# A change to a kernel

A Trainium2 kernel in Tile. Each change is traced through the code before it is run; then its result is given, and at the end why.

## The inputs

From the reference program:

~~~python
D_MODEL = 1024
BATCH = 1
SEQ = 1024
DEPTH = 1
D_A = 2 * D_MODEL
CHUNK = 128
G_A = D_A // 128
N_HEADS_B = 8
HEAD_DIM_B = 128
D_B = N_HEADS_B * HEAD_DIM_B
PATTERNS = ((128, 1), (512, 4), (2048, 16))
N_SIDE = 64
BLK = 64
NEG = -1e30
EPS = 1e-6
SPLIT_WIDTHS = (D_A, D_A, D_A, D_B, D_B, D_B, D_B, D_MODEL, D_MODEL)
N_IN = sum(SPLIT_WIDTHS)
SPLIT_OFFS = tuple(int(o) for o in np.cumsum(SPLIT_WIDTHS)[:-1])
kernel_name = "hybrid_gmlp_dilated_attn_encoder"
_first_inputs = setup_inputs
_narrow_inputs = setup_inputs
_drawn_inputs = setup_inputs
def setup_inputs(seed: int = 0) -> dict:
    key = jax.random.key(seed)
    ks = jax.random.split(key, 14)
    f32 = jnp.float32
    nrm = lambda k, shape, scale: jax.random.normal(k, shape, f32) * scale
    return {
        "x": jax.random.normal(ks[0], (BATCH, SEQ, D_MODEL), f32),
        "w_in": nrm(ks[1], (DEPTH, D_MODEL, N_IN), D_MODEL ** -0.5),
        "b_gate": nrm(ks[2], (DEPTH, 2 * D_MODEL), 0.02),
        "g_pre": 1.0 + nrm(ks[3], (DEPTH, D_MODEL), 0.02),
        "g_post": 1.0 + nrm(ks[4], (DEPTH, D_MODEL), 0.02),
        "sgu_ln_g": 1.0 + nrm(ks[5], (DEPTH, D_A), 0.02),
        "sgu_ln_b": nrm(ks[6], (DEPTH, D_A), 0.02),
        "w_spatial": nrm(ks[7], (DEPTH, G_A, CHUNK, CHUNK), CHUNK ** -0.5),
        "b_spatial": 1.0 + nrm(ks[8], (DEPTH, G_A, CHUNK), 0.1),
        "w_proj_a": nrm(ks[9], (DEPTH, D_A, D_MODEL), D_A ** -0.5),
        "w_proj_b": nrm(ks[10], (DEPTH, D_B, D_MODEL), D_B ** -0.5),
        "w_out": nrm(ks[11], (DEPTH, D_MODEL, D_MODEL), D_MODEL ** -0.5),
    }
def setup_inputs(seed=0):
    import zlib
    import numpy as np
    out = dict(_first_inputs(seed))
    spreads = {}
    factors = {}
    for name, (base, spread) in spreads.items():
        noise = np.random.default_rng([zlib.crc32(name.encode()), seed]).standard_normal(out[name].shape)
        drawn = base * np.exp(spread * noise) if base else spread * noise
        out[name] = __import__('jax').numpy.asarray(drawn.astype(out[name].dtype))
    for name, factor in factors.items():
        out[name] = (out[name] * factor).astype(out[name].dtype)
    return out
def setup_inputs(seed=0):
    out = dict(_narrow_inputs(seed))
    wider = {'b_gate': 11.25, 'g_post': 4.57, 'sgu_ln_g': 6.56, 'sgu_ln_b': 6.38}
    for name, times in wider.items():
        mean = out[name].mean()
        out[name] = (mean + times * (out[name] - mean)).astype(out[name].dtype)
    return out
def setup_inputs(seed=0):
    import zlib
    import numpy as np
    out = dict(_drawn_inputs(seed))
    spreads = {}
    factors = {}
    for name, (base, spread) in spreads.items():
        noise = np.random.default_rng([zlib.crc32(name.encode()), seed]).standard_normal(out[name].shape)
        drawn = base * np.exp(spread * noise) if base else spread * noise
        out[name] = __import__('jax').numpy.asarray(drawn.astype(out[name].dtype))
    for name, factor in factors.items():
        out[name] = (out[name] * factor).astype(out[name].dtype)
    return out
~~~

## The kernel

This version passes the check below. Parts that the changes do not touch are left out, as marked.

~~~python
import math
from contextlib import ExitStack
import concourse.bass as bass
import concourse.tile as tile
from concourse import mybir
from concourse._compat import with_exitstack
from concourse.masks import make_identity
F32 = mybir.dt.float32
F32R = mybir.dt.float32r
BF16 = mybir.dt.bfloat16
AF = mybir.ActivationFunctionType
ALU = mybir.AluOpType
AX = mybir.AxisListType
PSUM = bass.MemoryType.PSUM
DRAM = bass.MemoryType.DRAM
P = 128
D = 1024
S = 1024
DA = 2048
DB = 1024
H = 8
E = 128
G = 16
KT = D // P
OFF_U, OFF_V, OFF_Z = 0, DA, 2 * DA
OFF_Q, OFF_K, OFF_VB, OFF_ZB = 3 * DA, 3 * DA + DB, 3 * DA + 2 * DB, 3 * DA + 3 * DB
OFF_GA, OFF_GB = 3 * DA + 4 * DB, 3 * DA + 4 * DB + D
EPS = 1e-6
NEG = -1e30
SCALE = E ** -0.5
# ... lines 31 to 50 left out
):
# ... lines 52 to 55 left out
    const = ctx.enter_context(tc.tile_pool(name="const", bufs=1))
    hpool = ctx.enter_context(tc.tile_pool(name="hpool", bufs=1))
    wpool = ctx.enter_context(tc.tile_pool(name="wpool", bufs=1))
    dram = ctx.enter_context(tc.tile_pool(name="dram", bufs=1, space=DRAM))
    psum = ctx.enter_context(tc.tile_pool(name="psum", bufs=1, space=PSUM))
    BUFS = {"mm": 2, "sc": 3, "tp": 1, "pv": 2}
    def bank(tag, name):
        return psum.tile([P, 512], F32, tag=tag, bufs=BUFS[tag], name=name)
    def banks(tags, name):
        return [bank(t, f"{name}_{i}") for i, t in enumerate(tags.split())]
    def f32(t):
        return t.bitcast(F32)
    ident = const.tile([P, P], F32, name="ident")
    make_identity(nc, ident)
    eps = const.tile([P, 1], F32, name="eps")
    nc.vector.memset(eps, EPS)
    mhalf = const.tile([P, 1], F32, name="mhalf")
    nc.vector.memset(mhalf, -0.5)
    half = const.tile([P, 1], F32, name="half")
    nc.vector.memset(half, 0.5)
    bg_half = const.tile([P, 16], F32, name="bg_half")
    lng = const.tile([P, G], F32, name="lng")
    mean = const.tile([P, 8, 2], F32, name="mean")
    rstd = const.tile([P, 8], F32, name="rstd")
    WB = 8
    def operand(src, name, low=nc.gpsimd):
        shape = list(src.shape)
        hi = wpool.tile(shape, F32R, tag="wh", bufs=WB, name=f"wh_{name}")
        nc.scalar.activation(hi, src, AF.Copy)
        lo = wpool.tile(shape, F32R, tag="wl", bufs=WB, name=f"wl_{name}")
        low.tensor_tensor(lo, src, f32(hi), ALU.subtract)
        return hi, lo
    def raw_tile(src, name, pool=None):
        raw = (pool or wpool).tile(list(src.shape), F32, tag="wr", bufs=2 if pool else 3, name=f"wr_{name}")
        nc.sync.dma_start(raw, src)
        return raw
    def cols_block(w, c0, k0, name):
        raw = raw_tile(w[k0 * P:(k0 + KT) * P, c0:c0 + P].rearrange("(k p) n -> p k n", p=P), name)
        res = []
        for g in range(2):
            hi, lo = operand(raw[:, 4 * g:4 * g + 4, :], f"{name}_{g}")
            res += [(hi[:, k, :], lo[:, k, :]) for k in range(4)]
        return res
    def row_pair(w, c0, k, name, lows=(nc.gpsimd, nc.gpsimd)):
        raw = raw_tile(w[k * P:(k + 2) * P, c0:c0 + 512].rearrange("(k p) n -> p k n", p=P), f"{name}_{k}")
        return [operand(raw[:, i, :], f"{name}_{k + i}", lows[i]) for i in range(2)]
    def rows_block(w, c0, name):
        return [g for k in range(0, KT, 2) for g in row_pair(w, c0, k, name)]
    def weight_sum(first, second, op, name):
        if second is None:
            return first
        s = wpool.tile(list(first.shape), F32, tag="ws", bufs=2, name=f"ws_{name}")
        nc.vector.tensor_tensor(s, first, second, op)
        return s
    def take(steps, n=None):
        while n is None or n > 0:
            if next(steps, steps) is steps:
                break
            if n is not None:
                n -= 1
    def rows_product(pss, lhss, rhs, before={}):
        for k, (rh, rl) in enumerate(rhs):
            if k in before:
                before[k]()
            for ps, lhs in zip(pss, lhss):
                nc.tensor.matmul(ps, lhs[k][0], rh, start=(k == 0), stop=False)
                nc.tensor.matmul(ps, lhs[k][0], rl, start=False, stop=False)
                nc.tensor.matmul(ps, lhs[k][1], rh, start=False, stop=(k == KT - 1))
    def split(hi, lo, src, low=nc.vector):
        nc.scalar.activation(hi, src, AF.Copy)
        low.tensor_tensor(lo, src, f32(hi), ALU.subtract)
    def power(dst, src, scale):
        nc.vector.tensor_scalar(dst, src, scale, eps[:dst.shape[0]], op0=ALU.mult, op1=ALU.add)
        nc.gpsimd.tensor_tensor(dst, dst, mhalf, ALU.pow)
    def quarter(j, b, name):
        return tuple(hpool.tile([P, 4, 512], F32R, tag=f"r{j}{b}{s}", name=f"{name}{j}{b}{s}") for s in "hl")
    def chunk_of(t, c):
        b, i = divmod(c, 4)
        return [tuple(t[k // 4][b][s][:, k % 4, i * P:(i + 1) * P] for s in range(2)) for k in range(KT)]
    def hi_lo(name, shape):
        return [dram.tile(shape, F32, name=f"{name}_{s}") for s in "hl"]
    v_hi, v_lo = hi_lo("vb", [S, DB])
    o_d = dram.tile([H, P, S], F32, name="o_d")
    t4_d = hi_lo("t4", [P, 4, 512])
    q_d = dram.tile([H, P, S], F32, name="q_d")
    k_d = dram.tile([H, P, 2, 4, 256], F32, name="k_d")
    z_d = dram.tile([H, P, S], F32, name="z_d")
    th_d = dram.tile([16, P, S], F32, name="th_d")
    v_d = dram.tile([S, DA], F32, name="v_d")
    y_d = dram.tile([G, P, S], F32, name="y_d")
    ma_d = dram.tile([KT, P, S], F32, name="ma_d")
    ws_d = dram.tile([4, P, 4, 2, P], F32, name="ws_d")
    wo_d = hi_lo("wo", [2, KT, P, 512])
    wsb_d = dram.tile([4, P, 4, P], F32, name="wsb_d")
    hT = [[quarter(j, b, "hT") for b in range(2)] for j in range(2)]
    sums_pool = tc.tile_pool(name="sums", bufs=1)
    smp = sums_pool.__enter__()
    R = {n: tuple(smp.tile([P, 4, 512], F32R, name=f"{n}{s}") for s in "hl") for n in ("t1", "t2", "t3")}
    R["r11"], R["r21"], R["r22"] = hT[0][0], hT[1][0], hT[1][1]
    with tc.tile_pool(name="start", bufs=1) as sp:
        ORDER = [0, 4, 1, 5, 2, 6, 3, 7]
        xts, stored = {}, []
        def scratch(tag, name):
            return wpool.tile([P, 512], F32, tag=tag, bufs=2, name=name) if tag == "th" else \
                sp.tile([P, 512], F32, tag=tag, name=name)
        def load_tile():
            c = ORDER[len(xts)]
            xts[c] = sp.tile([P, D], F32, tag="xt", bufs=6, name=f"xt{c}")
            nc.sync.dma_start(xts[c], x_t[c])
        load_tile()
        gpre = sp.tile([P, D], F32, name="gpre")
        nc.scalar.dma_start(gpre, g_pre.to_broadcast([P, D]))
        idle = wpool.tile([P, 512], BF16, tag="th", bufs=2, name="idle")
        nc.vector.memset(idle, 0.0)
        pt = bank("tp", "warm")
        for _ in range(14):
            nc.tensor.matmul(pt, idle[:, :P], idle, start=True, stop=True)
        def transposed(hl, i, src, name):
            pt = bank("pv", name)
            for k in range(4):
                nc.tensor.transpose(pt[:, k * P:(k + 1) * P], src[:, k * P:(k + 1) * P], ident)
            split(*[t[:, :, i * P:(i + 1) * P] for t in hl], pt.rearrange("p (k n) -> p k n", k=4))
        def norm_tile(c, load=1):
            b, i = divmod(c, 4)
            for _ in range(load):
                load_tile()
            xt = xts[c]
            ss = sp.tile([P, 2], F32, tag="ss", bufs=2, name=f"ss{c}")
            sq = bank("tp", f"sqx{c}")
            for j in range(2):
                nc.scalar.activation(sq, xt[:, 512 * j:512 * (j + 1)], AF.Square, accum_out=ss[:, j:j + 1])
            nc.vector.tensor_tensor(ss[:, 0:1], ss[:, 0:1], ss[:, 1:2], ALU.add)
            power(ss[:, 1:2], ss[:, 0:1], 1.0 / D)
            for j in range(2):
                xs = xt[:, 512 * j:512 * (j + 1)]
                nc.vector.scalar_tensor_tensor(xs, xs, ss[:, 1:2], gpre[:, 512 * j:512 * (j + 1)], op0=ALU.mult,
                                               op1=ALU.mult)
                transposed(hT[j][b], i, xs, f"xT{c}{j}")
        def v_out(c, cb, ps):
            vh = wpool.tile([P, 512], F32R, tag="ws", bufs=2, name=f"vh{cb}{c}")
            vl = sp.tile([P, 512], F32R, tag="vl", bufs=2, name=f"vl{cb}{c}")
            split(vh, vl, ps)
            for t, d in ((vh, v_hi), (vl, v_lo)):
                stored.append(nc.sync.dma_start(d[c * P:(c + 1) * P, 512 * cb:512 * (cb + 1)], f32(t)))
        def sum_tile(i):
            x = {(j, b): xts[4 * b + i][:, 512 * j:512 * (j + 1)] for j in range(2) for b in range(2)}
            t1, t2, t3, t4 = [scratch(t, f"{n}f{i}") for n, t in (("t1", "th"), ("t2", "sa"), ("t3", "sb"), ("t4", "sc"))]
            for n, t, first, second, op, eng in (("t3", t3, x[1, 1], x[0, 1], ALU.subtract, nc.vector),
                                                 ("t1", t1, x[0, 1], x[0, 0], ALU.subtract, nc.gpsimd),
                                                 ("t2", t2, t3, x[0, 0], ALU.add, nc.vector),
                                                 ("t4", t4, x[1, 0], t2, ALU.subtract, nc.gpsimd)):
                eng.tensor_tensor(t, first, second, op)
                if n in R:
                    transposed(R[n], i, t, f"{n}T{i}")
                else:
                    hl = [sp.tile([P, 4, P], F32R, tag=f"ss{q}", name=f"{n}{q}{i}") for q in "hl"]
                    transposed(hl, 0, t, f"{n}T{i}")
                    for t_, d in zip(hl, t4_d):
                        stored.append(nc.sync.dma_start(d[:, :, i * P:(i + 1) * P], f32(t_)))
        col = sp.tile([P, 1], F32, name="col")
        nc.vector.memset(col, 1.0)
        def spatial_weights(q):
# ... lines 218 to 227 left out
            hl = [sp.tile([P, 4, P], F32R, tag=f"ss{s}", name=f"wt{s}{q}") for s in "hl"]
            split(*hl, wf.rearrange("p (g n) -> p g n", g=4))
            for s in range(2):
                nc.sync.dma_start(ws_d[q][:, :, s, :], f32(hl[s]))
# ... lines 232 to 235 left out
            for g in range(4):
                gs = slice(g * P, (g + 1) * P)
                nc.tensor.matmul(pb[:, gs], shift[0:2, gs], rowsum[0:2, gs], start=True, stop=True)
            wb = wpool.tile([P, 512], F32, tag="ws", bufs=2, name=f"wb{q}")
# ... lines 240 to 242 left out
        rows = sp.tile([32, P], F32, name="rows")
        nc.scalar.dma_start(rows[0:16, :], b_gate.rearrange("o (k p) -> (o k) p", p=P))
        nc.scalar.dma_start(rows[16:32, :], ln_g.rearrange("o (k p) -> (o k) p", p=P))
        wv = []
        for k in range(0, KT, 2):
            if k == 2:
                norm_tile(4, 0)
# ... lines 250 to 256 left out
        for cb, cs, tags, ahead in ((0, (0, 4), "mm mm", {2: norm(1), 5: norm(5)}),
                                    (0, (1, 5), "sc sc", {0: norm(2), 2: sums(0), 3: norm(6), 5: sums(1), 6: norm(3), 7: norm(7, 0)}),
                                    (0, (2, 6, 3, 7), "sc tp mm mm", {3: sums(2)}),
                                    (1, (0, 4, 1, 5), "sc sc sc tp", {3: sums(3)}),
                                    (1, (2, 6, 3, 7), "mm mm sc sc", {})):
# ... lines 262 to 273 left out
    for t, src in zip(R["t4"], t4_d):
        with tc.issue_after(stored[-1].ins):
            nc.sync.dma_start(f32(t), src)
    STEPS = [("p1", (0, 0), "r11"), ("p6", "s2", "t2"), ("p2", (0, 1), "r21"), ("p7", "s3", "t3"),
             ("p5", "s1", "t1"), ("p4", (1, 1), "t4"), ("p3", "s4", "r22")]
    with tc.tile_pool(name="proj", bufs=1) as ap:
        def ctile(name):
            return ap.tile([P, 512], F32, tag="c", bufs=10, name=name)
        def weight_operands(quart, name, early=(wpool, "ws")):
            kept = {}
            def sum_of(n):
                if n not in kept:
                    x, y, op = {"s1": (lambda: quart((1, 0)), lambda: quart((1, 1)), ALU.add),
                                "s2": (lambda: sum_of("s1"), lambda: quart((0, 0)), ALU.subtract),
                                "s3": (lambda: quart((0, 0)), lambda: quart((1, 0)), ALU.subtract),
                                "s4": (lambda: quart((0, 1)), lambda: sum_of("s2"), ALU.subtract)}[n]
                    first, second = x(), y()
                    pool, tag = early if n in ("s1", "s2") else (ap, "s")
                    s = kept[n] = pool.tile(list(first.shape), F32, tag=tag, bufs=2, name=f"ws_{name}{n}")
                    nc.vector.tensor_tensor(s, first, second, op)
                return kept[n]
            return lambda n: sum_of(n) if isinstance(n, str) else quart(n)
        def seven(name, units, product_of, use):
            acc, u2, u3 = {}, {}, {}
            for n, weights, rn in STEPS:
# ... lines 299 to 319 left out
                yield
        def features(w, c0, name, use, pool=ap):
            raw = [raw_tile(w[4 * j * P:4 * (j + 1) * P, c0:c0 + 256].rearrange("(k p) n -> p k n", p=P),
                            f"{name}{j}", pool if j else None) for j in range(2)]
            weights_of = weight_operands(lambda ij: raw[ij[1]][:, :, ij[0] * P:(ij[0] + 1) * P], name)
            def product_of(n, weights, r, pss, first):
                lh, ll = operand(weights_of(weights), name + n)
                for k in range(4):
                    nc.tensor.matmul(pss[0], lh[:, k, :], r[0][:, k, :], start=(first and k == 0), stop=False,
                                     skip_group_check=True)
                    nc.tensor.matmul(pss[0], lh[:, k, :], r[1][:, k, :], start=False, stop=False,
                                     skip_group_check=True)
                    nc.tensor.matmul(pss[0], ll[:, k, :], r[0][:, k, :], start=False, stop=(k == 3),
                                     skip_group_check=True)
# ... lines 334 to 339 left out
            def product_of(n, weights, r, pss, first):
                for q in range(2):
                    wh, wl = operand(weights_of[q](weights), f"{name}{n}{q}")
                    for c in range(4):
                        dst = pss[c // 2][:, 256 * (c % 2):256 * (c % 2 + 1)]
                        for k in range(2):
                            th, tl = [t[:, 2 * q + k, c * P:(c + 1) * P] for t in r]
                            last = q == 1 and k == 1 and c % 2 == 1
                            nc.tensor.matmul(dst, th, wh[:, k, :], start=(first and q == 0 and k == 0 and c % 2 == 0),
                                             stop=False, skip_group_check=True)
                            nc.tensor.matmul(dst, th, wl[:, k, :], start=False, stop=False, skip_group_check=True)
                            nc.tensor.matmul(dst, tl, wh[:, k, :], start=False, stop=last, skip_group_check=True)
            return seven(name, {"p1": "mm mm", "p6": "pv pv", "p7": "sc sc", "p5": "sc tp"}, product_of, use)
        def store(dst):
            def use(i, b, _, c, src):
                if src is not c:
                    nc.scalar.activation(c, src, AF.Copy)
                nc.sync.dma_start(dst[i][:, 512 * b:512 * (b + 1)], c)
            return use
        def store_parts(dst):
            def use(i, b, _, c, src):
                hi = wpool.tile([P, 4, P], F32R, tag="th", bufs=2, name=f"hi{dst.tensor.name}{i}{b}")
                lo = ap.tile([P, 4, P], F32R, tag="c", bufs=10, name=f"lo{dst.tensor.name}{i}{b}")
                src = src.rearrange("p (j r) -> p r j", r=4)
                nc.scalar.activation(hi, src, AF.Copy, scale=SCALE)
                nc.vector.scalar_tensor_tensor(lo, src, SCALE, f32(hi), op0=ALU.mult, op1=ALU.subtract)
                for s, t in enumerate((hi, lo)):
                    nc.sync.dma_start(dst[i][:, s, :, P * b:P * (b + 1)], f32(t))
            return use
        def gate_z(h):
            def use(i, b, _, c, src):
                th = wpool.tile([P, 512], F32, tag="th", bufs=2, name=f"zth{h}{i}{b}")
                nc.scalar.activation(th, src, AF.Tanh, scale=0.5)
                nc.vector.scalar_tensor_tensor(c, th, 1.0, src, op0=ALU.add, op1=ALU.mult)
                nc.sync.dma_start(z_d[h + i][:, 512 * b:512 * (b + 1)], c)
            return use
        def gate(m):
            def use(i, b, _, c, src):
                nc.scalar.activation(c, src, AF.Tanh, bias=bg_half[:, m + i:m + i + 1], scale=0.5)
                nc.scalar.activation(c, c, AF.Identity, bias=half, scale=0.5)
                nc.sync.dma_start(th_d[m + i][:, 512 * b:512 * (b + 1)], c)
            return use
        def gates(m, **kw):
            return features(w_in, OFF_GA + m * P, f"g{m}", gate(m), **kw)
        take(gates(0, pool=None))
        stats = ap.tile([P, 8, 8, 6], F32, name="stats")
        def v_use(cb):
            def use(i, b, u, c, src):
                nc.scalar.activation(c, src, AF.Gelu_apprx_tanh)
                for k in range(2):
                    nc.vector.bn_stats(stats[:, 4 * b + 2 * u + k, 2 * cb + i, :], c[:, 256 * k:256 * (k + 1)])
                c0 = 512 * cb + 256 * i
                nc.sync.dma_start(v_d.rearrange("(c p) n -> p c n", p=P)[:, 4 * b + 2 * u:4 * b + 2 * u + 2, c0:c0 + 256],
                                  c.rearrange("p (c n) -> p c n", c=2))
            return use
        with tc.tile_pool(name="values", bufs=1) as vp:
            for cb in range(4):
                take(tokens(w_in, OFF_V + 512 * cb, f"va{cb}", v_use(cb)))
        mixing_pool = tc.tile_pool(name="mixing", bufs=1)
# ... lines 399 to 402 left out
        def spatial(g, b, t):
            vn = mp.tile([P, 4, P], F32, tag="vn", bufs=2, name=f"vn{g}{b}")
            nc.sync.dma_start(vn, v_d.rearrange("(c p) n -> p c n", p=P)[:, 4 * b:4 * b + 4, g * P:(g + 1) * P])
            wst = mp.tile([P, 2 * P], F32R, tag="wst", bufs=1, name=f"wst{g}{b}")
            nc.sync.dma_start(f32(wst), ws_d[g // 4][:, g % 4].rearrange("p s n -> p (s n)"))
            wsb = mp.tile([P, 1, P], F32, tag="wsb", bufs=1, name=f"wsb{g}{b}")
# ... lines 409 to 412 left out
            vh, vl = [mp.tile([P, 4, P], F32R, tag=f"v{s}", bufs=1, name=f"v{s}{g}{b}") for s in "hl"]
# ... lines 414 to 430 left out
        def mixing(g, ts):
            for i in range(2):
                for b in range(2):
                    yield from spatial(g + i, b, ts.pop((i, b)))
# ... lines 435 to 439 left out
        for g in range(0, G, 2):
            us, ts = {}, {}
            def u_use(i, b, _, c, src):
                nc.scalar.activation(c, src, AF.Gelu_apprx_tanh)
                us[i, b] = c
            def z_use(i, b, _, c, src):
                th = wpool.tile([P, 512], F32, tag="th", bufs=2, name=f"th{g}{i}{b}")
                nc.scalar.activation(th, src, AF.Tanh, scale=0.5)
                nc.vector.scalar_tensor_tensor(c, th, 1.0, src, op0=ALU.add, op1=ALU.mult)
                nc.vector.tensor_tensor(c, c, us[i, b], ALU.mult)
                ts[i, b] = c
# ... lines 451 to 456 left out
            late = mixing(g, ts)
            beside = others[len(others) * g // G:len(others) * (g + 2) // G]
            at = (i for f in beside for i, _ in enumerate(f()))
            for n, _ in enumerate(at):
                take(late, 8 * (n + 1) // (7 * len(beside)) - 8 * n // (7 * len(beside)))
            take(late)
        mixing_pool.__exit__(None, None, None)
    sums_pool.__exit__(None, None, None)
    with tc.tile_pool(name="heads", bufs=1) as hp, tc.tile_pool(name="attn", bufs=1) as ap:
        def queries_keys(h, res):
            def pair(nm, shape):
                return [hp.tile([P] + shape, F32R, tag=f"{nm}{s}", name=f"{nm}{s}{h}") for s in "hl"]
            res["qr"], res["qc"], res["kr"] = pair("qr", [4, 256]), pair("qc", [8, P]), pair("kr", [4, 256])
            for b in range(2):
                t = wpool.tile([P, 512], F32, tag="ws", bufs=2, name=f"q{h}{b}")
                nc.sync.dma_start(t, q_d[h][:, 512 * b:512 * (b + 1)])
                split(*[w[:, :, b * P:(b + 1) * P] for w in res["qr"]], t.rearrange("p (j r) -> p r j", r=4))
                split(*[w[:, 4 * b:4 * b + 4, :].rearrange("p a (r i) -> p a r i", r=4) for w in res["qc"]],
                      t.rearrange("p (a i r) -> p a r i", a=4, r=4), nc.gpsimd)
                yield
            for s in range(2):
                nc.sync.dma_start(f32(res["kr"][s]), k_d[h][:, s])
                yield
            for x, terms, shape in (("ta", alibi_a, [P, 256]), ("te", alibi_e, [P, 2, 192]), ("tb", alibi_b, [P, 384])):
                res[x] = hp.tile(shape, F32, tag=x, name=f"{x}{h}")
                nc.sync.dma_start(res[x], terms[h])
        def residue_values(h, res):
            res["vb"] = []
            for s, vd in enumerate((v_hi, v_lo)):
                b_ = ap.tile([P, 4, 2, E], F32R, tag=f"vb{s}", name=f"vbt{s}{h}")
                vt_ = vd.rearrange("(b j r) n -> j r b n", b=2, r=4)
                for bb in range(2):
                    nc.sync.dma_start(f32(b_[:, :, bb, :]), vt_[:, :, bb, h * P:(h + 1) * P])
                res["vb"].append(b_)
        def chunk_values(h, res):
            hs = slice(h * P, (h + 1) * P)
            res["va"], res["ve"] = [], []
            for s, vd in enumerate((v_hi, v_lo)):
                a_ = ap.tile([P, 7, E], F32R, tag=f"va{s}", name=f"va{s}{h}")
                e_ = ap.tile([64, 2, E], F32R, tag=f"ve{s}", name=f"ve{s}{h}")
                va_src = vd[64:960, hs].rearrange("(a i r) e -> r i a e", i=32, r=4)
                ve_src = vd.rearrange("(c i r) n -> r i c n", i=16, r=4)
                for r in range(4):
                    nc.sync.dma_start(f32(a_[32 * r:32 * (r + 1)]), va_src[r])
                    nc.sync.dma_start(f32(e_[16 * r:16 * (r + 1)]), ve_src[r][:, 0:16:15, hs])
                res["va"].append(a_)
                res["ve"].append(e_)
        def scores(h, res):
            qr, qc, kr, ta, te, tb = [res[n] for n in ("qr", "qc", "kr", "ta", "te", "tb")]
            own = res["own"] = hp.tile([P, 2, 8, 2], F32, tag="own", bufs=2, name=f"own{h}")
            wts = res["wts"] = {}
            order = [(1, (i, i + 1)) for i in (0, 2, 4, 6)] + [(0, (0, 7)), (0, (1, 2)), (0, (3, 4)), (0, (5, 6))]
            for half, pair in order:
                ps = bank("sc", f"sc{h}{half}{pair[0]}").rearrange("p (t n) -> p t n", t=2)
                st = (hp if half else ap).tile([P, 2, 256], F32, tag=f"st{half}", bufs=8 if half else 6, name=f"st{h}{half}{pair[0]}")
                n = 256
                for t, idx in enumerate(pair):
                    if half:
                        b, r = divmod(idx, 4)
                        lhs = [w[:, r, b * P:(b + 1) * P] for w in qr]
                        blocks = [(0, 256, [w[:, r, :] for w in kr])]
                        bias = tb[:, P * (1 - b):P * (1 - b) + 256]
                    else:
                        lhs = [w[:, idx, :] for w in qc]
                        if idx in (0, 7):
                            w0, n, j0 = (64, 192, 0) if idx == 0 else (P, 192, 208)
                            blocks = [(0, w0, [w[:, :, j0:j0 + w0 // 4] for w in kr]),
                                      (w0, n - w0, [w[:, :, j0 + w0 // 4:j0 + n // 4] for w in kr])]
                            bias = te[:, t, :]
                        else:
                            j0 = 32 * idx - 16
                            blocks = [(0, 256, [w[:, :, j0:j0 + 64].rearrange("p r (u i) -> p u r i", u=2)
                                                for w in kr])]
                            bias = ta
                    for c0, w, rhs in blocks:
                        dst = ps[:, t, c0:c0 + w]
                        if len(rhs[0].shape) == 3:
                            dst = dst.rearrange("p (r i) -> p r i", r=4)
                        elif len(rhs[0].shape) == 4:
                            dst = dst.rearrange("p (u r i) -> p u r i", u=2, r=4)
                        nc.tensor.matmul(dst, lhs[0], rhs[0], start=True, stop=False)
                        nc.tensor.matmul(dst, lhs[0], rhs[1], start=False, stop=False)
                        nc.tensor.matmul(dst, lhs[1], rhs[0], start=False, stop=True)
                    nc.vector.tensor_tensor_reduce(st[:, t, :n], ps[:, t, :n], bias, -1.0, -NEG, ALU.add, ALU.min,
                                                   own[:, half, idx, 0:1])
                for t, idx in enumerate(pair):
                    wts[half, idx] = st[:, t, :n]
                    nc.scalar.activation(st[:, t, :n], st[:, t, :n], AF.Exp, bias=own[:, half, idx, 0:1], scale=-1.0,
                                         accum_out=own[:, half, idx, 1:2])
                yield
        def exchange(h, res, half):
            own = res["own"]
            if half == 0:
                res["oth"] = ap.tile([P, 2, 8, 2], F32, tag="oth", bufs=2, name=f"oth{h}")
            for i in range(4):
                for j in range(4):
                    src = own[32 * i:32 * (i + 1), 1 - half].rearrange("p (b a) s -> p b a s", a=4)[:, :, j, :]
                    dst = res["oth"][32 * j:32 * (j + 1), half].rearrange("p (b a) s -> p b a s", a=4)[:, :, i, :]
                    (nc.gpsimd, nc.vector)[half].tensor_copy(dst, src)
                if i % 2:
                    yield
        def normalise(h, res):
            own = res["own"]
            oth = res["oth"]
            dd = ap.tile([P, 2, 2, 8], F32, tag="dd", bufs=2, name=f"dd{h}")
            nm = ap.tile([P, 2, 8], F32, tag="nm", bufs=2, name=f"nm{h}")
            nc.vector.tensor_tensor(nm, own[:, :, :, 0], oth[:, :, :, 0], ALU.min)
            nc.vector.tensor_tensor(dd[:, 0], nm, own[:, :, :, 0], ALU.subtract)
            nc.vector.tensor_tensor(dd[:, 1], nm, oth[:, :, :, 0], ALU.subtract)
            nc.scalar.activation(dd, dd, AF.Exp)
            nc.vector.tensor_tensor(nm, dd[:, 0], own[:, :, :, 1], ALU.mult)
            nc.vector.tensor_tensor(dd[:, 1], dd[:, 1], oth[:, :, :, 1], ALU.mult)
            nc.vector.tensor_tensor(nm, nm, dd[:, 1], ALU.add)
            nc.vector.reciprocal(nm, nm)
            nc.vector.scalar_tensor_tensor(nm, nm, 0.5, dd[:, 0], op0=ALU.mult, op1=ALU.mult)
            res["nm"] = nm
        def scale(res, half, idx):
            w, f = res["wts"][half, idx], res["nm"][:, half, idx:idx + 1]
            if half == 0 and idx in (3, 7):
                nc.gpsimd.tensor_scalar(w, w, f, None, op0=ALU.mult)
            elif half:
                nc.vector.tensor_scalar(w, w, f, None, op0=ALU.mult)
            else:
                nc.scalar.activation(w, w, AF.Copy, scale=f)
        TILES = [[(1, r), (1, 4 + r)] for r in range(4)] + [[(0, 0), (0, 1), (0, 2)], [(0, 3), (0, 4)], [(0, 7)],
                                                           [(0, 5), (0, 6)], []]
        def weigh(h, res):
            va, ve, vb, wts = [res[n] for n in ("va", "ve", "vb", "wts")]
            o = ap.tile([P, S], F32, tag="o", bufs=1, name=f"o{h}")
            def keys(jobs, n, w, name):
                pt = bank(turn[0], f"p{name}")
                turn.reverse()
                for c0, src in jobs:
                    nc.tensor.transpose(pt[:n, c0:c0 + P], src, ident)
                hi = ap.tile([P, 512], F32R, tag="pth", bufs=LAG + 1, name=f"pth{name}")
                lo = ap.tile([P, 512], F32R, tag="ptl", bufs=LAG + 1, name=f"ptl{name}")
                split(hi[:n, :w], lo[:n, :w], pt[:n, :w])
                return hi, lo
            pr, turn = {}, ["tp", "sc"]
            def residue(r):
# ... lines 597 to 602 left out
                dst = pr[rp][:, 256 * rr:256 * (rr + 1)]
                for i, (vs, t, kb) in enumerate([(v, pw[0], kb) for kb in range(2) for v in vb]
                                                + [(vb[0], pw[1], kb) for kb in range(2)]):
                    nc.tensor.matmul(dst, vs[:, r, kb, :], t[:, 256 * kb:256 * (kb + 1)],
# ... lines 607 to 611 left out
            def add(jobs):
                while len(po) < 2:
                    po.append(bank("pv", f"pc{h}{len(po)}"))
                for l, r_ in ((0, 0), (1, 0), (0, 1)):
                    for b, cs, vs, pw in jobs:
                        nc.tensor.matmul(po[b][:, cs], vs[l], pw[r_], start=(done[b] == 0), stop=(done[b] == 14),
                                         skip_group_check=True)
                        done[b] += 1
            def block(idx, u, w=P):
                c0 = 0 if u == 0 else 64 if idx == 0 else P
                return wts[0, idx][:, c0:c0 + w]
            def ends():
                pw = keys([(0, block(0, 0, 64)), (P, block(7, 1, 64))], 64, 2 * P, f"e{h}")
                yield
                add([(b, slice(3 * P * b, 3 * P * b + P), [v[:, b, :] for v in ve],
                      [t[:64, b * P:(b + 1) * P] for t in pw]) for b in range(2)])
            def chunk(a0):
                n = 2 if a0 < 7 else 1
                phl = keys([(256 * (a - a0) + P * u, block(a - 1 + u, 1 - u)) for a in range(a0, a0 + n)
                            for u in range(2)], P, 256 * n, f"a{h}{a0}")
                yield
                jobs = []
                for a in range(a0, a0 + n):
                    pw = [t[:, 256 * (a - a0):256 * (a - a0 + 1)] for t in phl]
                    vs = [v[:, a - 1, :] for v in va]
                    if a == 4:
                        jobs += [(0, slice(3 * P, 512), vs, [t[:, :P] for t in pw]),
                                 (1, slice(0, P), vs, [t[:, P:] for t in pw])]
                    else:
                        b, c0 = divmod((a - 1) * P, 512)
                        jobs.append((b, slice(c0, c0 + 256), vs, pw))
                add(jobs)
            begun = []
            for i, stage in enumerate([residue(r) for r in range(4)] + [chunk(1), chunk(3), ends(), chunk(5), chunk(7)]):
                next(stage)
                begun.append(stage)
                if len(begun) > LAG:
                    take(begun.pop(0))
                for tile_ in TILES[i + 2] if i + 2 < len(TILES) else []:
                    scale(res, *tile_)
                yield
            for stage in begun:
                take(stage)
            for b in range(2):
                hs = slice(512 * b, 512 * (b + 1))
                o4 = o[:, hs].rearrange("p (a i r) -> p a i r", a=4, r=4)
                nc.vector.tensor_tensor(o4, po[b].rearrange("p (a r i) -> p a i r", a=4, r=4), o4, ALU.add)
                nc.sync.dma_start(o_d[h][:, hs], o[:, hs])
        def mlp_tiles(b, half, ya):
            for q in (2 * half, 2 * half + 1):
                ya[q] = quarter(*((0, 0), (1, 1), (0, 1), (1, 0))[q], f"ya{b}{q}")
                for k in range(0, 4, 2):
                    t = raw_tile(y_d[4 * q + k:4 * q + k + 2, :, 512 * b:512 * (b + 1)].rearrange("k p n -> p k n"),
                                 f"yf{b}{q}{k}")
                    for i in range(2):
                        split(ya[q][0][:, k + i, :], ya[q][1][:, k + i, :], t[:, i, :], (nc.vector, nc.gpsimd)[i])
                        yield
        LAG = 2
        PAIRS = (2, 2, 2, 2, 0, 0, 0, 0, 0)
        BESIDE = (2, 1, 1, 2, 1, 2, 3, 3, 3, 4)
        MLP_ORDER = [(b, p, half) for b in range(2) for p in range(KT // 2) for half in range(2)]
        def mlp_weights():
            for b, p, half in MLP_ORDER:
                for m in (2 * p, 2 * p + 1):
                    raw = raw_tile(w_pa[8 * half * P:8 * (half + 1) * P, m * P:(m + 1) * P].rearrange(
                        "(k p) n -> p k n", p=P), f"pa{b}{m}{half}")
                    for g in range(2):
                        yield operand(raw[:, 4 * g:4 * g + 4, :], f"pa{b}{m}{half}{g}",
                                      nc.vector if (b, p) == (0, 0) else nc.gpsimd)
        def mlp_products(ya):
            more = mlp_weights()
            queue = [next(more) for _ in range(WB - 1)]
            pss, nxt = {}, mlp_tiles(0, 1, ya)
            for b, p, half in MLP_ORDER:
                if p == 3 and half and b == 0:
                    nxt = mlp_tiles(1, 0, ya)
                elif p == 0 and not half and b == 1:
                    nxt = mlp_tiles(1, 1, ya)
                elif half:
                    take(nxt)
                bs = slice(512 * b, 512 * (b + 1))
                for m in (2 * p, 2 * p + 1):
                    if not half:
                        pss[m] = bank("mm", f"pa{b}{m}")
                    else:
                        th = wpool.tile([P, 512], F32, tag="th", bufs=2, name=f"tha{b}{m}")
                        nc.sync.dma_start(th, th_d[m][:, bs])
                    for q in (2 * half, 2 * half + 1):
                        lh, ll = queue.pop(0)
                        for k in range(4):
                            rh, rl = [t[:, k, :] for t in ya[q]]
                            last = q == 3 and k == 3
                            nc.tensor.matmul(pss[m], lh[:, k, :], rh, start=(q == 0 and k == 0), stop=False)
                            nc.tensor.matmul(pss[m], lh[:, k, :], rl, start=False, stop=False)
                            nc.tensor.matmul(pss[m], ll[:, k, :], rh, start=False, stop=last)
                            if k == 3:
                                queue += [w for w in [next(more, None)] if w]
                            if last:
                                nc.vector.tensor_tensor(th, th, pss[m], ALU.mult)
                                nc.sync.dma_start(ma_d[m][:, bs], th)
                            if k % 2:
                                take(nxt, 1)
                            yield
        ya = {}
        take(mlp_tiles(0, 0, ya))
        steps = mlp_products(ya)
        heads = [{} for _ in range(H + 1)]
        take(queries_keys(0, heads[0]))
        take(steps, 8)
        residue_values(0, heads[0])
        chunk_values(0, heads[0])
        for _ in scores(0, heads[0]):
            take(steps, 1)
        take(exchange(0, heads[0], 0))
        take(exchange(0, heads[0], 1))
        normalise(0, heads[0])
        for tile_ in TILES[0] + TILES[1]:
            scale(heads[0], *tile_)
        for _ in queries_keys(1, heads[1]):
            take(steps, 3)
        for h in range(H):
            more = h + 1 < H
            pairs = scores(h + 1, heads[h + 1]) if more else iter(())
            ahead = queries_keys(h + 2, heads[h + 2]) if h + 2 < H else iter(())
            for i, _ in enumerate(weigh(h, heads[h])):
                take(pairs, PAIRS[i])
                take(steps, BESIDE[i])
                if i == 3 and more:
                    residue_values(h + 1, heads[h + 1])
                if more and i == 3:
                    take(exchange(h + 1, heads[h + 1], 0))
                    late = exchange(h + 1, heads[h + 1], 1)
                if more and i in (5, 6):
                    take(late, 1)
                if more and i == 7:
                    normalise(h + 1, heads[h + 1])
                if more and i == 8:
                    for tile_ in TILES[0] + TILES[1]:
                        scale(heads[h + 1], *tile_)
                if i > 4:
                    take(ahead, 1)
            if more:
                chunk_values(h + 1, heads[h + 1])
            take(ahead)
            take(steps, BESIDE[9])
    with tc.tile_pool(name="tail", bufs=1) as tp:
        y = {}
        def gated_heads(h, b):
            bs = slice(512 * b, 512 * (b + 1))
            o, z = [tp.tile([P, 2, 512], F32, tag=t, bufs=n, name=f"{t}{h}{b}") for t, n in (("o", 2), ("z", 1))]
            for t, src in ((o, o_d), (z, z_d)):
                nc.sync.dma_start(t, src[h:h + 2, :, bs].rearrange("k p n -> p k n"))
            for i in range(2):
                y[h + i, b] = [tp.tile([P, 512], F32R, name=f"y{s}{h + i}{b}") for s in "hl"]
                nc.gpsimd.tensor_tensor(o[:, i, :], o[:, i, :], z[:, i, :], ALU.mult)
                split(*y[h + i, b], o[:, i, :])
                yield
        ready = (_ for h in range(0, H, 2) for b in range(2) for _ in gated_heads(h, b))
        wb = {}
        for i in range(16):
            take(ready, 1)
            take(steps, 4)
            if i == 8:
                take(steps, 8)
        take(steps)
        m_ = [[quarter(j, b, "m") for b in range(2)] for j in range(2)]
        sso = tp.tile([P, 8, 4], F32, name="sso")
        banks_ = "sc pv sc pv sc tp mm mm".split()
        def next_bank(name):
            banks_.append(banks_.pop(0))
            return bank(banks_[-1], name)
        wo = {}
        def load_o(i, ks):
            for k in ks:
                if i == 0 and k > 2:
                    wo[i, k] = [wpool.tile([P, 512], F32R, tag=f"w{s}", bufs=WB, name=f"wo{s}{k}") for s in "hl"]
                else:
                    wo[i, k] = [tp.tile([P, 512], F32R, tag=f"y{s}{k}0" if i else f"wo{s}{k}", name=f"wo{s}{i}{k}")
                                for s in "hl"]
                for s in range(2):
                    nc.sync.dma_start(f32(wo[i, k][s]), wo_d[s][i, k])
        wb[0] = cols_block(w_pb, 0, 0, "pb0")
        for m in range(KT):
            if m + 1 < KT:
                wb[m + 1] = cols_block(w_pb, (m + 1) * P, 0, f"pb{m + 1}")
            if m == 4:
                load_o(0, range(3))
            elif m == 7:
                load_o(0, range(3, KT))
            for b in range(2):
                bs = slice(512 * b, 512 * (b + 1))
                th = wpool.tile([P, 512], F32, tag="th", bufs=2, name=f"thb{b}{m}")
                nc.sync.dma_start(th, th_d[8 + m][:, bs])
                ma = wpool.tile([P, 512], F32, tag="ws", bufs=2, name=f"mb{b}{m}")
                nc.sync.dma_start(ma, ma_d[m][:, bs])
                ps = next_bank(f"pb{b}{m}")
                for k, (lh, ll) in enumerate(wb[m]):
                    rh, rl = y[k, b]
                    nc.tensor.matmul(ps, lh, rh, start=(k == 0), stop=False)
                    nc.tensor.matmul(ps, lh, rl, start=False, stop=False)
                    nc.tensor.matmul(ps, ll, rh, start=False, stop=(k == KT - 1))
                nc.vector.tensor_tensor(th, th, ps, ALU.mult)
                nc.gpsimd.tensor_tensor(ma, th, ma, ALU.add)
                split(*[t[:, m % 4, :] for t in m_[m // 4][b]], ma)
        load_o(1, range(KT))
        gp = tp.tile([P, D], F32, tag="z", name="gp")
        nc.sync.dma_start(gp, g_post.to_broadcast([P, D]))
        def out_last(c, pss):
            x_ = wpool.tile([P, D], F32, tag="wr", bufs=3, name=f"xr{c}")
            nc.sync.dma_start(x_, x_t[c])
            out_ = tp.tile([P, D], F32, tag="o", bufs=2, name=f"out{c}")
            nc.vector.tensor_tensor(sso[:, c, 2:3], sso[:, c, 0:1], sso[:, c, 1:2], ALU.add)
            power(sso[:, c, 3:4], sso[:, c, 2:3], 1.0 / D)
            for q in range(2):
                qs = slice(512 * q, 512 * (q + 1))
                d = out_[:, qs]
                nc.vector.scalar_tensor_tensor(d, pss[q], sso[:, c, 3:4], gp[:, qs], op0=ALU.mult, op1=ALU.mult)
                (nc.vector if q and c == 7 else nc.gpsimd).tensor_tensor(d, d, x_[:, qs], ALU.add)
                (nc.scalar if q and c == 7 else nc.sync).dma_start(o_t[c][:, qs], d)
        pss = {}
        for b in range(2):
            for i in range(2):
                for c in range(4 * b, 4 * b + 4):
                    ps = pss[c, i] = next_bank(f"o{c}{i}")
                    for k in range(KT):
                        (wh, wl), (mh, ml) = wo[i, k], chunk_of(m_, c)[k]
                        nc.tensor.matmul(ps, mh, wh, start=(k == 0), stop=False)
                        nc.tensor.matmul(ps, mh, wl, start=False, stop=False)
                        nc.tensor.matmul(ps, ml, wh, start=False, stop=(k == KT - 1))
                    sq = wpool.tile([P, 512], F32, tag="th", bufs=2, name=f"sq{i}{c}")
                    nc.scalar.activation(sq, ps, AF.Square, accum_out=sso[:, c, i:i + 1])
                    if i:
                        out_last(c, [pss[c, 0], pss[c, 1]])
_INS = ['x', 'w_in', 'b_gate', 'g_pre', 'g_post', 'sgu_ln_g', 'sgu_ln_b', 'w_spatial', 'b_spatial',
        'w_proj_a', 'w_proj_b', 'w_out']
_OUTS = [((1, 1024, 1024), 'float32')]
# ... lines 848 to 861 left out
def kernel(**inputs):
# ... lines 863 to 870 left out
    for name in _INS + list(tables):
        a = _np.ascontiguousarray(tables[name] if name in tables else inputs[name])
        arrays[f"in_{name}_dram"] = a
        args.append(nc.dram_tensor(f"in_{name}_dram", a.shape, _mybir.dt.from_np(a.dtype), kind="ExternalInput").ap())
    for i, (shape, dtype) in enumerate(_OUTS):
        dt = _mybir.dt.from_np(_np.dtype(dtype))
        args.append(nc.dram_tensor(f"out_{i}_dram", shape, dt, kind="ExternalOutput").ap())
# ... lines 878 to 882 left out
~~~

## The check

Each version is built for the chip and then run in the instruction-level simulator with its race detector on. The run must end, and the outputs must be finite and agree with the reference within bounds. A version can fail by a data race, a semaphore race, a deadlock, NaN or inf, wrong values, a read of memory that it has not written, or a refusal by the build. The simulator fills memory that was never written with NaN and refuses most reads of bytes that still belong to an earlier tile. Tile gives a tile its slot at its first write; tiles of one tag take their slots in the order in which the code first writes them, while other ready work may be reordered; a deadlock over slots is found when the kernel is built. The race detector takes semaphore waits and drains, with what follows from them, as order. Queue order serves between TensorE's matmuls and transposes, except in the row-tile case below; on another engine it does not order a compute instruction's write after an earlier compute instruction's read, whatever the distance. It also counts as data races, when nothing orders them, two engines on one PSUM bank and 32-partition quadrant, reads included; two matmuls from different row tiles of one tiling mode into one bank and quadrant; and two Pool instructions in which different Q7 cores both read or both write the same 16 partitions, the cores being counted from each operand's start partition. A wait on an engine's compute instruction covers its earlier compute instructions. Most reads of SBUF or PSUM bytes last written under another tensor's name are refused, padding included.

## Change 1, to the kernel above

~~~diff
--- before.py
+++ after.py
@@ -77,7 +77,7 @@
     lng = const.tile([P, G], F32, name="lng")
     mean = const.tile([P, 8, 2], F32, name="mean")
     rstd = const.tile([P, 8], F32, name="rstd")
-    WB = 8
+    WB = 6
     def operand(src, name, low=nc.gpsimd):
         shape = list(src.shape)
         hi = wpool.tile(shape, F32R, tag="wh", bufs=WB, name=f"wh_{name}")
@@ -192,8 +192,12 @@
                                                op1=ALU.mult)
                 transposed(hT[j][b], i, xs, f"xT{c}{j}")
         def v_out(c, cb, ps):
-            vh = wpool.tile([P, 512], F32R, tag="ws", bufs=2, name=f"vh{cb}{c}")
-            vl = sp.tile([P, 512], F32R, tag="vl", bufs=2, name=f"vl{cb}{c}")
+            if cb:
+                vhl = sp.tile([P, 2, 512], F32R, tag="xt", bufs=6, name=f"vhl{c}")
+                vh, vl = vhl[:, 0, :], vhl[:, 1, :]
+            else:
+                vh = wpool.tile([P, 512], F32R, tag="ws", bufs=2, name=f"vh{c}")
+                vl = sp.tile([P, 512], F32R, tag="vl", bufs=2, name=f"vl{c}")
             split(vh, vl, ps)
             for t, d in ((vh, v_hi), (vl, v_lo)):
                 stored.append(nc.sync.dma_start(d[c * P:(c + 1) * P, 512 * cb:512 * (cb + 1)], f32(t)))
@@ -508,7 +512,7 @@
             order = [(1, (i, i + 1)) for i in (0, 2, 4, 6)] + [(0, (0, 7)), (0, (1, 2)), (0, (3, 4)), (0, (5, 6))]
             for half, pair in order:
                 ps = bank("sc", f"sc{h}{half}{pair[0]}").rearrange("p (t n) -> p t n", t=2)
-                st = (hp if half else ap).tile([P, 2, 256], F32, tag=f"st{half}", bufs=8 if half else 6, name=f"st{h}{half}{pair[0]}")
+                st = (hp if half else ap).tile([P, 2, 256], F32, tag=f"st{half}", bufs=8, name=f"st{h}{half}{pair[0]}")
                 n = 256
                 for t, idx in enumerate(pair):
                     if half:
@@ -650,13 +654,21 @@
                 for tile_ in TILES[i + 2] if i + 2 < len(TILES) else []:
                     scale(res, *tile_)
                 yield
-            for stage in begun:
+            zs = []
+            for b in range(2):
+                zs.append(wpool.tile([P, 512], F32, tag="ws", bufs=2, name=f"zt{h}{b}"))
+                nc.sync.dma_start(zs[b], z_d[h][:, 512 * b:512 * (b + 1)])
+            for i, stage in enumerate(begun):
                 take(stage)
+                if i + 1 < len(begun):
+                    yield
             for b in range(2):
                 hs = slice(512 * b, 512 * (b + 1))
                 o4 = o[:, hs].rearrange("p (a i r) -> p a i r", a=4, r=4)
                 nc.vector.tensor_tensor(o4, po[b].rearrange("p (a r i) -> p a i r", a=4, r=4), o4, ALU.add)
+                nc.gpsimd.tensor_tensor(o[:, hs], o[:, hs], zs[b], ALU.mult)
                 nc.sync.dma_start(o_d[h][:, hs], o[:, hs])
+            yield
         def mlp_tiles(b, half, ya):
             for q in (2 * half, 2 * half + 1):
                 ya[q] = quarter(*((0, 0), (1, 1), (0, 1), (1, 0))[q], f"ya{b}{q}")
@@ -667,8 +679,7 @@
                         split(ya[q][0][:, k + i, :], ya[q][1][:, k + i, :], t[:, i, :], (nc.vector, nc.gpsimd)[i])
                         yield
         LAG = 2
-        PAIRS = (2, 2, 2, 2, 0, 0, 0, 0, 0)
-        BESIDE = (2, 1, 1, 2, 1, 2, 3, 3, 3, 4)
+        BESIDE = (3, 2, 2, 3, 2, 3, 3, 3, 3)
         MLP_ORDER = [(b, p, half) for b in range(2) for p in range(KT // 2) for half in range(2)]
         def mlp_weights():
             for b, p, half in MLP_ORDER:
@@ -729,16 +740,24 @@
             scale(heads[0], *tile_)
         for _ in queries_keys(1, heads[1]):
             take(steps, 3)
+        before = iter(())
         for h in range(H):
             more = h + 1 < H
             pairs = scores(h + 1, heads[h + 1]) if more else iter(())
             ahead = queries_keys(h + 2, heads[h + 2]) if h + 2 < H else iter(())
-            for i, _ in enumerate(weigh(h, heads[h])):
-                take(pairs, PAIRS[i])
-                take(steps, BESIDE[i])
+            stages = weigh(h, heads[h])
+            for i in range(9):
+                take(stages, 1)
+                take(before, 1)
+                if i < 4:
+                    take(pairs, 1)
+                    take(steps, 1)
+                    take(pairs, 1)
+                    take(steps, BESIDE[i] - 1)
+                else:
+                    take(steps, BESIDE[i])
                 if i == 3 and more:
                     residue_values(h + 1, heads[h + 1])
-                if more and i == 3:
                     take(exchange(h + 1, heads[h + 1], 0))
                     late = exchange(h + 1, heads[h + 1], 1)
                 if more and i in (5, 6):
@@ -748,25 +767,24 @@
                 if more and i == 8:
                     for tile_ in TILES[0] + TILES[1]:
                         scale(heads[h + 1], *tile_)
+                    chunk_values(h + 1, heads[h + 1])
                 if i > 4:
                     take(ahead, 1)
-            if more:
-                chunk_values(h + 1, heads[h + 1])
             take(ahead)
-            take(steps, BESIDE[9])
+            before = stages
+        for _ in before:
+            take(steps, 3)
     with tc.tile_pool(name="tail", bufs=1) as tp:
         y = {}
-        def gated_heads(h, b):
-            bs = slice(512 * b, 512 * (b + 1))
-            o, z = [tp.tile([P, 2, 512], F32, tag=t, bufs=n, name=f"{t}{h}{b}") for t, n in (("o", 2), ("z", 1))]
-            for t, src in ((o, o_d), (z, z_d)):
-                nc.sync.dma_start(t, src[h:h + 2, :, bs].rearrange("k p n -> p k n"))
+        def load_heads(h, b):
+            tag, n = (("o", 2), ("z", 1))[h // 2 % 3 == 2]
+            t = tp.tile([P, 2, 512], F32, tag=tag, bufs=n, name=f"yf{h}{b}")
+            nc.sync.dma_start(t, o_d[h:h + 2, :, 512 * b:512 * (b + 1)].rearrange("k p n -> p k n"))
             for i in range(2):
                 y[h + i, b] = [tp.tile([P, 512], F32R, name=f"y{s}{h + i}{b}") for s in "hl"]
-                nc.gpsimd.tensor_tensor(o[:, i, :], o[:, i, :], z[:, i, :], ALU.mult)
-                split(*y[h + i, b], o[:, i, :])
+                split(*y[h + i, b], t[:, i, :], (nc.vector, nc.gpsimd)[i])
                 yield
-        ready = (_ for h in range(0, H, 2) for b in range(2) for _ in gated_heads(h, b))
+        ready = (_ for h in range(0, H, 2) for b in range(2) for _ in load_heads(h, b))
         wb = {}
         for i in range(16):
             take(ready, 1)
@@ -783,7 +801,7 @@
         wo = {}
         def load_o(i, ks):
             for k in ks:
-                if i == 0 and k > 2:
+                if i == 0 and k > 4:
                     wo[i, k] = [wpool.tile([P, 512], F32R, tag=f"w{s}", bufs=WB, name=f"wo{s}{k}") for s in "hl"]
                 else:
                     wo[i, k] = [tp.tile([P, 512], F32R, tag=f"y{s}{k}0" if i else f"wo{s}{k}", name=f"wo{s}{i}{k}")
@@ -795,9 +813,9 @@
             if m + 1 < KT:
                 wb[m + 1] = cols_block(w_pb, (m + 1) * P, 0, f"pb{m + 1}")
             if m == 4:
-                load_o(0, range(3))
+                load_o(0, range(5))
             elif m == 7:
-                load_o(0, range(3, KT))
+                load_o(0, range(5, KT))
             for b in range(2):
                 bs = slice(512 * b, 512 * (b + 1))
                 th = wpool.tile([P, 512], F32, tag="th", bufs=2, name=f"thb{b}{m}")
~~~

### Trace

1. Hunks in order.
- `WB = 8` becomes 6: slots of wpool tags `wh` and `wl`, and the queue length `WB - 1` in `mlp_products`.
- `v_out`: for `cb` 1 the two halves come from one `[P, 2, 512]` tile on tag `xt` (6 slots) of `sp`, instead of `ws` and `vl`.
- `scores`: tag `st0` goes from 6 to 8 slots.
- `weigh`: loads `z_d` into two `ws` tiles, yields between the trailing stages, multiplies `o` by z on Pool, yields at the end.
- `PAIRS` removed, `BESIDE` altered.
- Head loop: `weigh` of head h is finished during head h+1 through `before`; `chunk_values(h + 1)` moves to i == 8.
- Tail: `gated_heads` becomes `load_heads` (no z load, no multiply); splits alternate DVE and Pool.
- `load_o`: the boundary moves from 3 to 5 between tail-pool `wo` tiles and wpool `w{s}` tiles.

2. `WB`. Every operand pair comes from `hi = wpool.tile(shape, F32R, tag="wh", bufs=WB, ...)` and `lo` likewise on `wl`. Question: how many pairs does each user hold at once?
- `features`/`product_of`: one pair, consumed by its matmuls, so six suffice.
- `cols_block`: two pairs per block; the loop holds `wb[m]` and `wb[m + 1]`, four pairs.
- `mlp_products`: five queued, one popped; the next is appended at k == 3, before the last matmuls of the popped one have all been written. At most six.
- `load_o(0, range(5, KT))` at m == 7: three pairs beside the two of `wb[7]`, five in all.
These all fit six slots.

3. `rows_block` and `row_pair` remain. `row_pair` returns two operands for rows k and k+1, each `[P, 512]`; `rows_block` runs k = 0, 2, 4, 6 and so returns eight pairs. In the start phase, `wv = []` is followed by `for k in range(0, KT, 2):`, the same four trips. The statement that fills `wv` is among lines 250 to 256, left out, but `row_pair` is the printed helper that makes operands two rows at a time, and it has no pool argument: its tiles can only be `wh` and `wl`.

4. The consumer is `rows_product(pss, lhss, rhs, before)`: `for k, (rh, rl) in enumerate(rhs)` with `stop=(k == KT - 1)`, so `rhs` has eight pairs. The schedule gives three passes with `cb` 0, over token tiles (0, 4), (1, 5) and (2, 6, 3, 7), then two with `cb` 1. The same eight weight pairs of a column block serve all its passes: nothing printed reloads them between passes of one `cb`.

5. Trace of slots with six buffers. Pairs for rows 0 to 5 take `wh` slots 0 to 5. Pair 6 has its first write in `nc.scalar.activation(hi, src, AF.Copy)`, which needs a released slot. The earliest tile of the tag is pair 0. A tile is released only after all its accessors, and the last accessor of pair 0 is the k = 0 matmul of the third `cb` 0 pass.

6. Can that matmul run before pair 6 is written? In the first pass PE reaches k = 6, `nc.tensor.matmul(ps, lhs[k][0], rh, ...)`, which reads pair 6. The first pass's accumulation on `mm mm` is not complete without it. Question: might the scheduler pull the k = 0 matmul of the third pass ahead? That pass uses banks `sc tp mm mm`, and its last two groups need the two `mm` slots, held by the first pass until `split` in `v_out` has read a finished product. The finished product needs k = 6 and k = 7. So pair 0's last reader waits for `mm`, `mm` waits for the first pass to finish, the first pass waits for pair 6, and pair 6 waits for pair 0. The cycle closes whatever ready work is reordered.

7. Does `cb` 1 escape the same count? Its passes are (0, 4, 1, 5) on `sc sc sc tp` and (2, 6, 3, 7) on `mm mm sc sc`; the second takes `sc` again while the first holds all three. Again eight pairs over two passes, with the same cycle. With 8 slots each block fits exactly, which agrees with the passing code.

8. `v_out` on `xt`. `[P, 2, 512]` is 4 KiB per partition, equal to `[P, D]` F32, so the tag does not grow. The slots come free as `sum_tile` finishes with `xts`; `sum_tile(3)` is placed at k = 3 inside the first `cb` 1 pass, before that pass's `v_out` writes. `vh` and `vl` are disjoint halves, both written by `split` before the stores. No fault here.

9. `st0` with 8 slots: four tiles per head, so two heads fit, which the delayed `weigh` needs, as head h's `chunk` stages run beside head h+1. The growth is 4 KiB, against 8 KiB given back by `wh` and `wl`.

10. `weigh` tail and head loop. After nine yields two stages are in `begun`. In head h+1, i = 0: `take(before, 1)` loads both `zs` and finishes the first; i = 1 finishes the second, adds `po`, multiplies and stores. Head h+1 completes its first residue at i = 2, when its own `begun` exceeds `LAG` 2, after `o` and `po` of head h are done in code order. The `zs` bytes come from `z_d`, stored by `gate_z` in the proj phase under the same name. The Pool multiply has SBUF operands on matching partitions. The last head is drained by `for _ in before`.

11. `chunk_values(h + 1)` at i == 8 writes `va` and `ve` before head h's last two stages, `chunk(5)` and `chunk(7)`, read the old ones. With one slot the new DMA must wait for those matmuls. Their transposed keys are already made in the first halves of the stages, so they do not need the new `va`; the DMA simply goes later. No cycle is shown.

12. `load_heads`: h // 2 of 0, 1 and 3 use `o`, 2 uses `z`; each tile is `[P, 2, 512]`, read by two splits and released. `gp` on `z` and `out_` on `o` keep their shapes. The tail pool grows by 8 KiB from two more `wo` pairs, set off by the smaller `wh`/`wl`.

13. Weighing. The later hunks hold together. The fault met first is the two lost slots: eight row operands of the v projection must be live together over several passes, and six slots leave pair 6 waiting on a release that depends on it. The only reservation is the left-out line that fills `wv`. The expected outcome is a slot deadlock found when the kernel is built.

Verdict before the run: it deadlocks (chance of passing: 8 in 100).

### Result

The version deadlocked.

~~~text
DeadlockException: Deadlock detected!
Tile wh_vb0_6_321 (needed by I-322, InstActivation from kernel.py::84) is waiting for a slot of tag 'wh' of pool 'wpool' (bufs=6); all of that tag's slots are held by wh_vb0_0_171, wh_vb0_1_175, wh_vb0_2_237, wh_vb0_3_241, wh_vb0_4_278, wh_vb0_5_282.
Tile wr_vb1_4_900 (needed by I-901, InstDMACopy from kernel.py::90) is waiting for a slot of tag 'wr' of pool 'wpool' (bufs=3); all of that tag's slots are held by wr_vb0_6_319, wr_vb1_0_880, wr_vb1_2_890.
Tile vb02_2_714 (needed by I-722, InstMatmult from kernel.py::121) is waiting for a slot of tag 'mm' of pool 'psum' (bufs=2); all of that tag's slots are held by vb00_0_360, vb00_1_361.
If the tiles on a line above must be live at the same time, raise bufs= for their tag or give some of them another tag.
  line 896, in kernel: with _tile.TileContext(nc) as tc:
~~~

## Trying a fix

Steps 5 and 6 found it: wh_vb0_6_321 cannot start while wh_vb0_0_171 to wh_vb0_5_282 hold all six wh slots. The wr and mm lines follow. The start phase needs two further pairs; placing them in its own pool keeps WB = 6 afterwards.

~~~diff
--- before.py
+++ after.py
@@ -79,9 +79,10 @@
     rstd = const.tile([P, 8], F32, name="rstd")
     WB = 6
-    def operand(src, name, low=nc.gpsimd):
+    def operand(src, name, low=nc.gpsimd, own=""):
         shape = list(src.shape)
-        hi = wpool.tile(shape, F32R, tag="wh", bufs=WB, name=f"wh_{name}")
+        pool, n = (sp, 1) if own else (wpool, WB)
+        hi = pool.tile(shape, F32R, tag=f"wh{own}", bufs=n, name=f"wh_{name}")
         nc.scalar.activation(hi, src, AF.Copy)
-        lo = wpool.tile(shape, F32R, tag="wl", bufs=WB, name=f"wl_{name}")
+        lo = pool.tile(shape, F32R, tag=f"wl{own}", bufs=n, name=f"wl_{name}")
         low.tensor_tensor(lo, src, f32(hi), ALU.subtract)
         return hi, lo
@@ -99,5 +100,6 @@
     def row_pair(w, c0, k, name, lows=(nc.gpsimd, nc.gpsimd)):
         raw = raw_tile(w[k * P:(k + 2) * P, c0:c0 + 512].rearrange("(k p) n -> p k n", p=P), f"{name}_{k}")
-        return [operand(raw[:, i, :], f"{name}_{k + i}", lows[i]) for i in range(2)]
+        return [operand(raw[:, i, :], f"{name}_{k + i}", lows[i],
+                        k + i if name in ("vb0", "vb1") and k == 6 else "") for i in range(2)]
     def rows_block(w, c0, name):
         return [g for k in range(0, KT, 2) for g in row_pair(w, c0, k, name)]
~~~

Rows 0 to 5 keep the six slots and rows 6 and 7 get one slot each in sp, so all eight pairs of a block can be live. The four tiles add 8 KiB to the start pool, exactly what WB = 6 frees in wpool. The risks are left-out callers, a left-out user of more than six pairs later, and a fault in the delayed head stages that the first deadlock hid. Passing is more likely than not. Chance of passing: 77 in 100.

The patched version passed the check.

The run confirms that the patch cures the fault for the check; the patched version was not run on a chip. `WB = 6` and all other lines of change 1 stay, at the price of 8 KiB more in the pool `sp` while the start phase lasts. That the left-out callers pass the names `vb0` and `vb1` to `row_pair` was read from the message's tile names, and the pass bears it out. The later hunks were not tested one by one.

## Why change 1 failed

The deciding rule is that a tile takes its slot at its first write, and that a slot comes free only after the last reader of the tile that holds it. The message shows the wait, and the printed code supplies the count of eight. Before the change, `WB = 8` gave one column block of the value projection exactly as many pairs as `rows_product` reads in a pass.

On a chip. The build stops while the instructions are being ordered, so no program exists and nothing reaches a chip.

The trace in hindsight. Steps 3 to 6 decided it. Step 3 rested on the left-out line that fills `wv`; the tile names in the message settle that the pairs are per row on `wh`.

Step 2 is false in one detail: in `mlp_products` the line `queue += [w for w in [next(more, None)] if w]` stands after the three k == 3 matmuls, so the next pair is appended after the last matmuls of the popped one are written, not before; the bound of six still holds. Step 11 is loose about `ve`: `chunk(5)` and `chunk(7)` read only `va`, and `ends()`, the reader of `ve`, is already finished at i == 8 before `chunk_values(h + 1)`. Neither slip touches the verdict, and the patched version passed with both places as they are.

Step 9 also gives a wrong reason for the eight slots of `st0`. The stages that are delayed into head h+1 have only their second halves left, and those read the tiles that `keys` returned and the values, not `st0`. Heads h and h+1 overlap in `st0` because `scores(h + 1)` runs before head h's chunk stages transpose its weights, and they did so before the change, with six slots. The verdict does not rest on this.

The sums of steps 9 and 12 hold: `st0` grows 2 x 2 KiB = 4 KiB, two more `wo` pairs are 8 KiB, and `wh` and `wl` give back 2 x 2 x 2 KiB = 8 KiB. The pools `attn` and `tail` are not open together, so the same 8 KiB may be set against both. The start pool is not open with either of them, so its four new tiles may draw on it too.

To carry over. When a change lowers the slot count of a shared tag, count for every user the tiles that must be live together, including operands reused over several passes whose own PSUM tiles wait on the first pass.
